# A change to a kernel

A Trainium2 kernel in raw Bass. Each change is traced through the code before it is run; then its result is given, and at the end why.

## The inputs

From the reference program:

~~~python
D_MODEL = 1024
BATCH = 1
SEQ = 512
DEPTH = 1
CTX_LEN = 256
GRID_W = 64
N_MIXERS = 2
EPS = 1e-6
N_MOD = 6
HG_EXPAND = 128
HG_HEADS = D_MODEL // HG_EXPAND
HG_DV = D_MODEL // HG_HEADS
HG_CHUNK = 64
N_HG_PROJ = 5
POOL_WINDOWS = (2, 4, 8, 16)
POOL_GROUPS = len(POOL_WINDOWS)
POOL_GDIM = D_MODEL // POOL_GROUPS
N_EXPERTS = 16
N_EXPERT_GROUPS = 4
EXPERTS_PER_GROUP = N_EXPERTS // N_EXPERT_GROUPS
TOP_K = 2
D_EXPERT = 256
DEPTH_2 = 2
CHUNK = 64
N_CONV_LAYERS = (DEPTH_2 + 1) // 2
N_GDN_LAYERS = DEPTH_2 // 2
CONV_WIDTH = 3
GDN_HEADS = 8
GDN_HEAD_DIM = D_MODEL // GDN_HEADS
GDN_QK_DIM = GDN_HEADS * GDN_HEAD_DIM
GDN_V_DIM = GDN_HEADS * GDN_HEAD_DIM
GDN_CONV_WIDTH = 4
GDN_IN_DIM = 2 * GDN_QK_DIM + 2 * GDN_V_DIM + 2 * GDN_HEADS
N_GROUPS = 8
EXPERTS_PER_GROUP_2 = 8
N_EXPERTS_2 = N_GROUPS * EXPERTS_PER_GROUP_2
D_EXPERT_2 = D_MODEL // 4
D_SHARED = D_MODEL // 2
MOE_BLOCK = 128
NORM_EPS = 1e-6
_drawn_inputs = setup_inputs
def setup_inputs(seed=0):
    out = dict(first_inputs(seed))
    for name, value in second_inputs(seed + 1).items():
        if name != "x":
            out[name + "_2"] = value
    return out
def setup_inputs(seed=0):
    import zlib
    import numpy as np
    out = dict(_drawn_inputs(seed))
    spreads = {}
    factors = {'ctx': 27.267,
     'c_ctx': 6.793,
     'hg_lb_bwd': 2.975,
     'gdn_norm_w_2': 14.11,
     'moe_group_b_2': 5.052,
     'moe_expert_b_2': 5.57,
     'hg_lb_fwd': 4.157}
    for name, (base, spread) in spreads.items():
        noise = np.random.default_rng([zlib.crc32(name.encode()), seed]).standard_normal(out[name].shape)
        drawn = base * np.exp(spread * noise) if base else spread * noise
        out[name] = __import__('jax').numpy.asarray(drawn.astype(out[name].dtype))
    for name, factor in factors.items():
        out[name] = (out[name] * factor).astype(out[name].dtype)
    return out
~~~

## The kernel

This version passes the check below. Parts that the changes do not touch are left out, as marked.

~~~python
F = 1024
NTOK = 512
NCTX = 256
EPS = 1e-6
class Dry:
    def __getattr__(self, name):
        return lambda *a, **k: self
    def __enter__(self):
        return self
    def __exit__(self, *a):
        return False
    def __gt__(self, other):
        return self
class Line:
    def __init__(self, name, sem, marks):
        self.name, self.sem, self.marks = name, sem, marks
    def begin(self, e):
        self.e, self.n, self.passed = e, 0, {}
    def mark(self, *label):
        self.n += 1
        if label:
            self.marks[label] = (self.sem, self.n)
        return self.sem, 1
    def here(self):
        return (self.sem, self.n)
    def end(self, name):
        self.marks["end", name, self.name] = self.here()
    def wait_ge(self, *marks):
        for m in marks:
            if m is not None and m[1] > self.passed.get(m[0], 0):
                self.e.wait_ge(m[0], m[1])
                self.passed[m[0]] = m[1]
    def skip(self, before):
        if before:
            self.e.wait_ge(self.sem, before)
        if self.n > before:
            self.e.sem_inc(self.sem, self.n - before)
class Arrive:
    def __init__(self, sem, marks):
        self.sem, self.marks, self.n = sem, marks, 0
    def next(self, *label):
        self.n += 1
        if label:
            self.marks[label] = (self.sem, 16 * self.n)
        return self.sem, 16
    def skip(self, e, before):
        if before:
            e.wait_ge(self.sem, 16 * before)
        if self.n > before:
            e.sem_inc(self.sem, 16 * (self.n - before))
class Turn:
    def __init__(self, which, held):
        self.which, self.held, self.n = list(which), held, 0
    def take(self, done):
        i = self.which[self.n % len(self.which)]
        self.n += 1
        before, self.held[i] = self.held.get(i), done
        return i, before
def program(nc, I, out):
    import concourse.bass as bass
    from concourse import mybir
    from contextlib import ExitStack
    f32 = mybir.dt.float32
    f32r = mybir.dt.float32r
    bf16 = mybir.dt.bfloat16
    i32 = mybir.dt.int32
    ACT = mybir.ActivationFunctionType
    ALU = mybir.AluOpType
    AX = mybir.AxisListType.X
    ctx = ExitStack()
    ctx.__enter__()
    def sb(name, shape, dt=f32):
        return ctx.enter_context(nc.sbuf_tensor(name, shape, dt))
    def sem(name):
        return ctx.enter_context(nc.semaphore(name))
    RINGN = 8
    second = {}
    AR0 = RINGN * 2048
    for at_, n in ((2048, 2 * 2048), (6 * 2048 + 1024, 1024), (AR0 + 30976, 1024), (2 * 2048, 2 * 2048), (4 * 2048, 4 * 2048), (AR0 + 23040, 2048), (AR0 + 29184, 512), *((AR0 + o, 4096) for o in (6144, 8192, 12288, 16384, 18432, 20480, 27136)),
                   *((AR0 + o, 6144) for o in (0, 17408, 23552))):
        with nc.sbuf_tensor(f"before{at_}", [128, at_], f32):
# ... lines 82 to 87 stand in the diff
    mf = sb("mf", [128, 128])
    mfi, mbi = sb("mfi", [128, 128], i32), sb("mbi", [128, 128], i32)
    mbc, mbsc, idc = (sb(n, [128, 64]) for n in ("mbc", "mbsc", "idc"))
    levc = [sb(f"lev{n}", [128, 64]) for n in (8, 16, 32, 64)]
    smask = sb("smask", [128, 768])
    iota = sb("iota", [128, 128])
    thr = sb("thr", [128, 24])
    epsc = sb("epsc", [128, 2])
    tok1 = sb("tok1", [128, 4])
    tile128 = sb("tile128", [128, 4])
    wrt = sb("wrt", [128, 584])
    cols = sb("cols", [128, 512])
    sc = sb("sc", [128, 24])
    mod1 = sb("mod1", [128, 96])
    mod2 = sb("mod2", [128, 96])
    nrm = sb("nrm", [128, 64])
    small = sb("small", [128, 256])
    lbc = sb("lbc", [128, 80])
    vec = sb("vec", [128, 432])
    PS = ctx.enter_context(nc.psum_tensor("PS", [128, 8, 512], f32))
    def view(off, *shape):
        n = 1
        for s in shape:
            n *= s
        v = ar[:, off:off + n]
        if len(shape) == 1:
            return v
        names = "abcd"[:len(shape)]
        return v.rearrange(f"p ({' '.join(names)}) -> p {' '.join(names)}", **dict(zip(names, shape)))
    def part(off):
        return second[AR0 + off][:, :].rearrange("p (k n) -> p k n", k=8)
    def bc(a, *shape):
        return a.to_broadcast([a.shape[0], *shape])
    marks, bank_of, slot_of, pair_of = {}, {}, {}, {}
    state = {}
# ... lines 123 to 129 stand in the diff
    d_comb = [sem(f"d_comb{i}") for i in range(8)]
    d_over = [[sem(f"d_over{j}_{i}") for i in range(n)] for j, n in enumerate((8, 8, 8))]
    def at(*label):
        m = marks.get(label)
        if m is None and not state["dry"]:
            raise KeyError(label)
        return m
    def fresh(dry):
        state.clear()
        state["dry"] = dry
        state["slots"], state["banks"], state["pairs"] = {}, {}, {}
        state["ring"] = {i: Arrive(s, marks) for i, s in enumerate(d_ring + d_more)}
        state["d"] = {n: Arrive(s, marks) for n, s in d_sem.items()}
        state["comb"] = [Arrive(s, marks) for s in d_comb]
        state["over"] = [[Arrive(s, marks) for s in row] for row in d_over]
    def D(name):
        return state["d"][name]
    def banks(*which):
        return Turn(which, state["banks"])
    def slots(*which):
        return Turn(which, state["slots"])
    def meet(line, name):
        line.wait_ge(*(at("end", name, o) for o in ("pe", "ve", "ac", "gp") if o != line.name), line.here())
    def bank(*label):
        return PS[:, bank_of.get(label, 0), :]
    def take(turn, *label, done=None):
        bank_of[label], before = turn.take(done or ("ev", *label))
        if before:
            P.wait_ge(at(*before))
        return PS[:, bank_of[label], :]
    def mm(o, l, r, st, sp):
        return P.e.matmul(o, l, r, start=st, stop=sp)
    def mm3(o, l, r, st, sp):
        mm(o, l[0], r[0], st, False)
        mm(o, l[1], r[0], False, False)
        return mm(o, l[0], r[1], False, sp)
    def tr(o, i):
        return P.e.transpose(o, i, ident[:, :])
    def act(o, i, f, *label, **kw):
        A.wait_ge(A.here())
        A.e.activation(o, i, f, **kw).then_inc(*A.mark(*label))
    def tables():
        A.e.preload_act_table_set("natural_log_exp_and_others")
    def tt(o, a, b, op, *label):
        V.wait_ge(V.here())
        V.e.tensor_tensor(o, a, b, op).then_inc(*V.mark(*label))
    def ts(o, a, s1, s2, op0, op1, *label):
        V.wait_ge(V.here())
        if s2 is None:
            V.e.tensor_scalar(o, a, s1, None, op0).then_inc(*V.mark(*label))
        else:
            V.e.tensor_scalar(o, a, s1, s2, op0, op1).then_inc(*V.mark(*label))
    def stt(o, a, s, b, op0, op1, *label):
        V.wait_ge(V.here())
        V.e.scalar_tensor_tensor(o, a, s, b, op0, op1).then_inc(*V.mark(*label))
    def red(o, a, op, *label):
        V.wait_ge(V.here())
        V.e.tensor_reduce(o, a, AX, op).then_inc(*V.mark(*label))
    def cp(o, a, *label):
        V.wait_ge(V.here())
        V.e.tensor_copy(o, a).then_inc(*V.mark(*label))
    def recip(o, a, *label):
        V.wait_ge(V.here())
        V.e.reciprocal(o, a).then_inc(*V.mark(*label))
    def gtt(o, a, b, op, *label):
        G.wait_ge(G.here())
        G.e.tensor_tensor(o, a, b, op).then_inc(*G.mark(*label))
    def gcp(o, a, *label):
        G.wait_ge(G.here())
        G.e.tensor_copy(o, a).then_inc(*G.mark(*label))
    def fill(o, v, *label):
        G.wait_ge(G.here())
        G.e.memset(o, v).then_inc(*G.mark(*label))
    def sel(o, i, pattern, base, cm, *label, op=ALU.is_ge, fillv=0.0):
        G.wait_ge(G.here())
# ... lines 205 to 213 stand in the diff
        if before:
            S.wait_ge(at(*before))
        S.e.dma_start(unit(*label, k=k, n=n), src).then_inc(*state["ring"][slot_of[label]].next("ld", *label))
    def cols_of(w, c0):
        return w[:, c0:c0 + 256].rearrange("(k p) n -> p k n", p=128)
    def load2(turn, src, *label):
        load(turn, src, 8, ("lo", *label), *label)
    def pair(*label):
        i = pair_of.get(label, 0)
        return [second[4 * 2048][:, (2 * i + j) * 2048:(2 * i + j + 1) * 2048].rearrange("p (k n) -> p k n", k=8) for j in range(2)]
    def high(done, *label):
        pair_of[label], before = state["pairs"]["turn"].take(done)
        A.wait_ge(at("ld", *label), at(*before) if before else None)
        act(pair(*label)[0], unit(*label), ACT.Copy, "hi", *label)
    def low(*label):
        hi, lo = pair(*label)
        V.wait_ge(at("ld", *label), at("hi", *label))
        tt(lo, unit(*label), hi.bitcast(f32), ALU.subtract, "lo", *label)
    def low_half(f, *label):
        hi, lo = pair(*label)
        c = slice(4 * f, 4 * f + 4)
        V.wait_ge(at("ld", *label), at("hi", *label))
        tt(lo[:, c, :], unit(*label)[:, c, :], hi[:, c, :].bitcast(f32), ALU.subtract, *(("lo", *label) if f else ()))
    def rsqrt(s, n, *label):
        act(s, s, ACT.Ln, scale=1.0 / n, bias=epsc[:, 0:1])
        act(s, s, ACT.Exp, *label, scale=-0.5)
    crep = [view(15104 + 256 * i, 8, 32) for i in range(2)]
    stage = view(16384, 4, 128)
    xl = view(20480, 4, F)
    xc = view(24576, 2, F)
    rows = lambda v: v.rearrange("(r p) -> r p", p=128)
    BM, N1, N2, LF, LB, CC = 0, 48, 56, 64, 80, 96
    STAGED = ((0, BM, rows(I["b_mod"][0])), (0, N1, rows(I["norm1_g"][0])), (0, N2, rows(I["norm2_g"][0])),
              (0, LF, I["hg_lb_fwd"].rearrange("a (r p) -> (a r) p", p=128)),
              (0, LB, I["hg_lb_bwd"].rearrange("a (r p) -> (a r) p", p=128)),
              (0, CC, rows(I["c"][0])), (0, CC + 8, rows(I["c_ctx"])), (0, CC + 16, rows(I["c_2"][0])),
              (1, 0, I["ada_b_2"].rearrange("a (r p) -> (a r) p", p=128)),
              (1, 96, I["conv_w_2"][0].rearrange("a (r p) -> (a r) p", p=128)),
              (2, 0, I["gdn_conv_w_2"][0].rearrange("a (r p) -> (a r) p", p=128)),
              (3, 0, I["norm_w_2"].rearrange("a b (r p) -> (a b r) p", p=128)),
              (3, 64, rows(I["final_g"])), (3, 72, rows(I["gdn_norm_w_2"][0])))
    colA, colB, colC, colD = (cols[:, j * 128:(j + 1) * 128] for j in range(4))
    ROWV, PLACE, ROWS = {}, {}, []
    place = 0
    for name, src in (("gnorm", I["hg_gnorm"][0]), ("rb", I["router_b"]),
                      ("gb0", I["moe_group_b_2"][0]), ("eb0", I["moe_expert_b_2"][0]),
                      ("gb1", I["moe_group_b_2"][1]), ("eb1", I["moe_expert_b_2"][1]),
                      ("alog", I["gdn_a_log_2"][0]), ("dt", I["gdn_dt_bias_2"][0])):
        n = src.shape[0]
        ROWV[name] = vec[:, place:place + n]
        PLACE[name] = place
        ROWS.append((ROWV[name], src))
        place += n
    mrows = [view(15616 + 256 * i, 256) for i in range(2)]
    m1 = mod1[:, :].rearrange("p (f v) -> p f v", v=2)
    m2 = [mod2[:, 48 * i:48 * i + 48] for i in range(2)]
    rs = small[:, 64:80]
    ABS1 = small[:, 0:48]
    hT = view(0, 8, 768)
    nd, la, lbm, lt = (lbc[:, 16 * i:16 * i + 16] for i in range(4))
    y_ds = {ne: nc.dram_tensor(f"y_d{ne}", ((ne + nov) * c_, F), f32, kind="Internal").ap()
            for ne, c_, nov in ((16, 64, 16),)}
    xn_d = nc.dram_tensor("xn_d", (NTOK, F), f32, kind="Internal").ap()
    x_d = nc.dram_tensor("x_d", (NTOK, F), f32, kind="Internal").ap()
    ALL = range(8)
    mb, mbs, *lev = (view(256 + 128 * i, 128) for i in range(6))
    mfull = view(1280, 128)
    ioti = view(0, 128).bitcast(i32)
    def blockmask(o, b):
        v = o[:, :].rearrange("p (j b) -> p j b", b=b)
        sel(v, ones[:, :].rearrange("p (j b) -> p j b", b=b), [[-b, 128 // b], [0, b]], 0, 1)
        sel(v, v, [[b, 128 // b], [0, b]], b - 1, -1)
    def consts_gp():
        fill(ident[:, :], 0.0)
        fill(ones[:, :], 1.0)
        fill(epsc[:, 0:1], EPS)
        fill(epsc[:, 1:2], 128 * EPS, "eps")
        sel(ident[:, :], ident[:, :], [[-1, 128]], 0, 1, "ident", op=ALU.not_equal, fillv=1.0)
        sel(triS[:, :], ones[:, :], [[1, 128]], -1, -1)
        gcp(trib[:, :], triS[:, :])
# ... lines 294 to 328 left out
        which = MODS[n // 24][1]
# ... lines 330 to 356 left out
    def first_sp():
        S.e.dma_start(xc, I["ctx"][0].rearrange("(t p) d -> p t d", p=128)).then_inc(*D("xc").next("ld", "xc"))
        S.e.dma_start(xl, I["x"][0].rearrange("(t p) d -> p t d", p=128)).then_inc(*D("xl").next("ld", "xl"))
        S.wait_ge(at("stage0"))
        for j, r, src in STAGED:
            S.e.dma_start(stage[r:r + src.shape[0], j, :], src).then_inc(*D("stage").next("ld", "stage"))
        turn = slots(*range(8))
        for n in range(8):
            mod_sp(n, turn)
        for o, src in ROWS:
            S.e.dma_start(o, src.partition_broadcast(128)).then_inc(*D("rows").next("ld", "rows"))
    def first_pe():
        turn = state["all"] = banks(0, 1, 2, 4, 5, 6, 7)
# ... lines 370 to 431 left out
        turn = slots(0, 1)
        turn.n = 1
# ... lines 434 to 441 left out
        turn = state["all"]
# ... lines 443 to 533 left out
    hraw = {key: ring[:, o:o + 1024].rearrange("p (k n) -> p k n", k=8)
# ... lines 535 to 540 left out
    def half_sp(key, h, done):
        c0 = {"q": 0, 0: 2 * F, 1: 3 * F}[key] + 128 * h
        S.wait_ge(at(*done))
        S.e.dma_start(hraw[key], w_in[:, c0:c0 + 128].rearrange("(k p) n -> p k n", p=128)).then_inc(*D(f"z{key}" if key != "q" else "zq").next("ld", "h", key, h))
# ... lines 545 to 554 left out
        turn = slots(0, 4)
# ... lines 556 to 595 left out
        turn = state["body"]
# ... lines 597 to 826 left out
        before = None
# ... lines 828 to 968 left out
    def gate_sp():
        turn = slots(0, 1)
# ... lines 971 to 973 left out
        S.wait_ge(at("ps", "g", 3, 1))
        S.e.dma_start(x, I["x"][0].rearrange("(t p) d -> p t d", p=128)).then_inc(*D("x").next("ld", "x"))
        turn = slots(2, 3, 0)
# ... lines 977 to 987 left out
    def gate_pe():
        turn = state["all"]
# ... lines 990 to 1000 left out
        prep_pe(MO[0])
# ... lines 1002 to 1006 left out
    def gate_ve():
# ... lines 1008 to 1035 left out
        for u in range(2):
# ... lines 1037 to 1043 left out
            prep_ve(MO[0], u)
# ... lines 1045 to 1127 left out
    def norm1_ac():
        for t in range(4):
            A.wait_ge(at("x1", t))
            square(x[:, t, :], 4 + t, "sq2", "h", t)
            if t == 3:
                h2T_ac(MO[0], 0)
        for t in range(1, 4):
            h2T_ac(MO[0], t)
    def norm1_ve():
        for t in range(4):
# ... lines 1138 to 1143 left out
            if t == 3:
                h2T_ve(MO[0], 0)
        h2T_ve(MO[0], 1)
        norm_mixed_ve("h", 3)
        for t in (2, 3):
            h2T_ve(MO[0], t)
# ... lines 1150 to 1237 left out
    MO = [Moe(0, "h", 16, abm[0], (I["moe_w_gate"][0], I["moe_w_up"][0], I["moe_w_down"][0]), None, m1[:, 40:48, 0], [I["router_w"]])]
    for i in range(2):
        MO.append(Moe(i + 1, "cg"[i], 64, abm[i + 1], (I["moe_w_gate_2"][i], I["moe_w_up_2"][i], I["moe_w_down_2"][i]),
# ... lines 1241 to 1254 left out
    def overflow(m, line, count, body, *arrivals):
        def rest(j):
            body(m.NS + j)
            if j + 1 < m.NV:
                maybe(line, count > m.G_ * (j + 1), lambda: rest(j + 1), *arrivals)
        j0 = m.NP - m.NS
        maybe(line, count > m.G_ * j0, lambda: rest(j0), *arrivals)
    def router_sp(m):
        if m.i:
            S.wait_ge(at("ps", "L", m.i - 1))
        c = 0
        for src in m.router:
            n = src.shape[1]
            S.e.dma_start(m.wr[:, :, c:c + n], src.rearrange("(p k) n -> p k n", p=128), allow_slow_non_contiguous=True).then_inc(*D(f"router{m.i}").next("router", m.i))
            c += n
    def moe_load(m, turn, n, ws, hs_=None):
# ... lines 1271 to 1276 left out
    def extra_load(m, turn, n, ws):
        S.wait_ge(at("ei", m.i))
        for w in ws:
            for h in range(m.G_):
                src, j = None, m.G_ * (n - m.NS) + h
                if not state["dry"]:
                    e = S.e.value_load(m.eii[0:1, j:j + 1], min_val=0, max_val=m.NE - 1)
                    src = m.weights[w][bass.ds(e, 1)].rearrange("a (p k) n -> p (a k) n", p=128)
                load(turn, src, (8, 8, 2)[w], done_with(m, n, w), "m", m.i, n, w, h)
    def done_with(m, n, w):
        return ("ps", "down", m.i, n) if w == 2 else ("ps", "gu", m.i, n, w)
    def moe_load_more(m, turn, n, count):
        apart = {(0, 0): 8, (0, 1): 11, (1, 0): 13} if m.shared and n == m.NS else {}
        if apart:
            state["slots"][13] = ("ps", "sd", m.i, 3, 1)
        for w in range(3):
            for h in range(m.G_):
                j = m.G_ * (n - m.NS) + h
                wt, k = m.weights[w], (8, 8, 2)[w]
                mine = slots(apart[w, h]) if (w, h) in apart else turn
                arrive = state["ring"][mine.which[mine.n % len(mine.which)]]
                def fetch():
                    src = None
                    if not state["dry"]:
                        e = S.e.value_load(m.eii[0:1, j:j + 1], min_val=0, max_val=m.NE - 1)
                        src = wt[bass.ds(e, 1)].rearrange("a (p k) n -> p (a k) n", p=128)
                    load(mine, src, k, done_with(m, n, w), "m", m.i, n, w, h)
                if h:
                    maybe(S, count > j, fetch, arrive)
                else:
                    fetch()
    SIDE = (1, 2, 1, 2, 2, 1, 2, 1, 0, 2, 2, 2, 2)
    def side_steps(n):
        return SIDE[n] if n < len(SIDE) else 0
    def piece_sp(m, q):
        p, w, h = q // 4, q // 2 % 2, q % 2
        src = m.shared[w][:, 256 * p:256 * p + 256].rearrange("(p h k) n -> p h k n", h=2, k=4)[:, h]
        load(slots(15 + h), src, 4, ("ps", "sh", m.i, p, w, h), "sh", m.i, p, w, h, n=1024)
    def shared_down_sp(m, j):
        load(slots((11, 8)[j]), m.shared[2][256 * j:256 * j + 256, :].rearrange("(k p) n -> p k n", p=128), 2, ("ps", "sd", m.i, 3, 1), "sd", m.i, j)
    def expert_sp(m, turn, n, w, h):
        load(turn, m.weights[w][m.G_ * n + h].rearrange("(p k) n -> p k n", p=128), 8, done_with(m, n, w), "m", m.i, n, w, h)
    def begin_sp(m, turn):
        free = ("ps", "cv", 11, 1) if m.i == 1 else ("ps", "rc", 7, 1)
        state["slots"].update({12: free, 13: free, 14: ("sq2", m.before, 3), 15: m.after, 16: m.after, 9: None, 10: None})
        expert_sp(m, slots(12), 0, 0, 0)
        expert_sp(m, slots(13), 0, 0, 1)
        for w, h in ((0, 2), (0, 3), (1, 0), (1, 1)):
            expert_sp(m, turn, 0, w, h)
        for q in range(2):
            piece_sp(m, q)
        for n, w, h in ((0, 1, 2), (0, 1, 3), (1, 0, 0), (1, 0, 1)):
            expert_sp(m, turn, n, w, h)
        S.wait_ge(at("xn_d", m.i), at("ps", "h2T", m.i, 3, 1))
        expert_sp(m, slots(9), 1, 0, 2)
        expert_sp(m, slots(10), 1, 0, 3)
        expert_sp(m, slots(14), 1, 1, 0)
        for q in range(2, 4):
            piece_sp(m, q)
        for h in range(1, 4):
            expert_sp(m, turn, 1, 1, h)
    def moe_sp(m, turn):
        if m.shared:
            begin_sp(m, turn)
        else:
            moe_load(m, turn, 0, (0, 1))
            moe_load(m, turn, 1, (0, 1))
            state["slots"].update({8: m.after, 9: None, 10: None, 17: ("ps", "L", m.i), 18: ("ps", "L", m.i)})
            S.wait_ge(at("xn_d", m.i), at("ps", "h2T", m.i, 3, 1))
            moe_load(m, slots(9, 10), 0, (2,))
            moe_load(m, slots(17, 18), 2, (0,))
            moe_load(m, slots(8), 2, (1,), (0,))
            moe_load(m, turn, 2, (1,), (1,))
        for n in range(m.NP):
            if m.shared and 2 <= n <= 5:
                piece_sp(m, n + 2)
            if m.shared and n in (6, 8):
                if n == 6:
                    state["slots"][11] = ("tokf2", m.i)
                else:
                    state["slots"][8] = ("ps", "sh", m.i, 1, 1, 1)
                shared_down_sp(m, n // 8)
            if n > 1 or n and m.shared:
                moe_load(m, turn, n - 1, (2,))
            if (0 if m.shared else 1) < n < m.NP - 1:
                moe_load(m, turn, n + 1, (0, 1))
            if n == 4 and m.i < 2:
# ... lines 1364 to 1370 stand in the diff
                S.e.dma_start(out[0, t * 128:(t + 1) * 128, :], x[:, t, :]).then_inc(*D("out").next("out"))
        elif m.shared:
            S.wait_ge(at("ps", "cm", m.i, m.NB - 1, 3, 1))
        else:
            S.wait_ge(at("comb", m.i, 7))
    def turn_pe(m, n):
        turn = state["units"]
        ba, bb = take(turn, "ta", m.i, n), take(turn, "tb", m.i, n)
        P.wait_ge(at("xg", m.i, n))
        for k in range(8):
            i = tr((ba, bb)[k // 4][:, (k % 4) * 128:(k % 4) * 128 + 128], XG[n % 3][:, k * 128:(k + 1) * 128])
        i.then_inc(*P.mark("ps", "turn", m.i, n))
    def gate_up_pe(m, n, between=None):
        turn = state["units"]
        b2 = take(turn, "gu", m.i, n, 0), take(turn, "gu", m.i, n, 1)
        P.wait_ge(at("ev", "ta", m.i, n), at("ev", "tb", m.i, n))
        for w, b in enumerate(b2):
            P.wait_ge(*(at("ld", "m", m.i, n, w, h) for h in range(m.G_)))
            us = [unit("m", m.i, n, w, h) for h in range(m.G_)]
            for k in range(8):
                for h in range(m.G_):
                    i = mm(b[m.hs2[h], 0:256], XGT[n % 2][:, k, m.C * h:m.C * h + m.W], us[h][:, k, :], k == 0, k == 7)
            i.then_inc(*P.mark("ps", "gu", m.i, n, w))
            if between and w == 0:
                next(between, None)
    def hidden_pe(m, n):
        b = take(state["units"], "hid", m.i, n)
        P.wait_ge(at("ev", "gu", m.i, n, 1))
        for f in range(2):
            i = tr(b[:, f * 128:(f + 1) * 128], AA[n % 2][:, f * 128:(f + 1) * 128])
        i.then_inc(*P.mark("ps", "hid", m.i, n))
    def down_pe(m, n):
        turn = state["units"]
        b2 = take(turn, "down", m.i, n, 0), take(turn, "down", m.i, n, 1)
        P.wait_ge(at("ev", "hid", m.i, n), *(at("ld", "m", m.i, n, 2, h) for h in range(m.G_)))
        us = [unit("m", m.i, n, 2, h, k=2) for h in range(m.G_)]
        for f, b in enumerate(b2):
            for k in range(2):
                for h in range(m.G_):
                    i = mm(b[m.hs2[h], :], AT[n % 2][:, k, m.hs2[h]], us[h][:, k, f * 512:(f + 1) * 512], k == 0, k == 1)
            i.then_inc(*P.mark(*(("ps", "down", m.i, n) if f else ("ps", "down0", m.i, n))))
    def combine_pe(m, n):
        P.wait_ge(at("W", m.i, n), at("ev", "down", m.i, n, 1))
        for t in range(4):
            for f in range(2):
                b = take(state["units"], "cm", m.i, n, t, f)
                for j in range(2):
                    i = mm(b, WT[:, 128 * t:128 * t + 128], YP[j][:, 512 * f:512 * f + 512], j == 0, j == 1)
                i.then_inc(*P.mark("ps", "cm", m.i, n, t, f))
    def shared_pe(m):
        turn = state["side"]
        for p in range(2):
            for w in range(2):
                b2 = [take(turn, "sh", m.i, p, w, f) for f in range(2)]
                for h in range(2):
                    u = unit("sh", m.i, p, w, h, k=4, n=1024)
                    P.wait_ge(at("ld", "sh", m.i, p, w, h))
                    for f, b in enumerate(b2):
                        for k in range(4):
                            P.wait_ge(at("h2", m.i, 4 * h + k))
                            i = mm(b, u[:, k, f * 128:(f + 1) * 128], H2T[:, 4 * h + k, :], h + k == 0, h == 1 and k == 3)
                        if f:
                            i.then_inc(*P.mark("ps", "sh", m.i, p, w, h))
                        yield
        for t in range(4):
            for n in range(2):
                b = take(turn, "sd", m.i, t, n)
                P.wait_ge(at("ld", "sd", m.i, 0), at("ld", "sd", m.i, 1), at("ev", "sh", m.i, 1, 1, 1))
                for k in range(4):
                    i = mm(b, SHA[:, k, t * 128:(t + 1) * 128], unit("sd", m.i, k // 2, k=2)[:, k % 2, n * 512:(n + 1) * 512], k == 0, k == 3)
                i.then_inc(*P.mark("ps", "sd", m.i, t, n))
                yield
    BB = [view(o, 8, 128) for o in (24576, 23552, 23552)]
    def prep_pe(m):
        b = take(state["all"], "crow", m.i)
        P.wait_ge(at("bb", m.i), at("router", m.i))
        for k in range(8):
            i = mm(b[:, 0:m.NR], BB[m.i][:, k, :], m.wr[:, k, :], k == 0, k == 7)
        i.then_inc(*P.mark("ps", "crow", m.i))
    def prep_ve(m, step):
# ... lines 1451 to 1495 left out
    def moe_pe(m):
# ... lines 1497 to 1545 left out
        count = count_of(m, P)
# ... lines 1547 to 1556 left out
        overflow(m, P, count, one)
# ... lines 1558 to 1788 left out
    def moe_ve(m):
# ... lines 1790 to 1822 left out
        count = count_of(m, V)
# ... lines 1824 to 1834 left out
        overflow(m, V, count, one)
# ... lines 1836 to 1889 left out
    def moe_ac(m):
# ... lines 1891 to 1924 left out
        count = count_of(m, A)
# ... lines 1926 to 1931 left out
        overflow(m, A, count, one, D("y0"), D("y1"))
# ... lines 1933 to 1952 left out
    def moe_gp(m):
# ... lines 1954 to 1967 left out
        count = count_of(m, G)
        overflow(m, G, count, lambda n: gather_gp(m, n))
# ... lines 1970 to 1997 left out
        turn = slots(0, 1, 2, 3)
# ... lines 1999 to 2003 left out
    def conv_pe():
        turn = state["all"]
        transposed2_pe(XN, "c0", turn, "m0")
        for n, (p, s) in enumerate(TODO):
# ... lines 2008 to 2018 left out
            if n == 2:
                prep_pe(MO[1])
# ... lines 2021 to 2023 left out
    def conv_ve():
        low("cv", 0)
        transposed2_ve(hc2, "c0", abn[0][0], H2T)
        for n in weights_of(CVS, lambda w: low(*w)):
# ... lines 2028 to 2044 left out
            if n == 1:
                prep_ve(MO[1], 0)
            if n == 3:
                prep_ve(MO[1], 1)
# ... lines 2049 to 2053 left out
        add_rows_ve("co", "c", MO[1])
    def conv_ac():
        A.wait_ge(at("ps", "down", 0, MO[0].NB - 1))
# ... lines 2057 to 2077 left out
        add_rows_ac("co", "c", MO[1])
# ... lines 2079 to 2101 left out
    tl, rtl = Place(ar, 30720, 32256), Place(ring, 3 * 2048, 8 * 2048)
# ... lines 2103 to 2124 left out
    graw = [ring[:, 1024 * i:1024 * i + 1024].rearrange("p (k n) -> p k n", k=8) for i in range(2)]
# ... lines 2126 to 2130 left out
        turn = state["all"]
# ... lines 2132 to 2145 left out
    def gates_pe():
        turn = state["all"]
# ... lines 2148 to 2153 left out
        prep_pe(MO[2])
# ... lines 2155 to 2163 left out
    def gates_first_ve():
        V.wait_ge(at("ps", "cm", 1, MO[1].NB - 1, 3, 1), at("passed", 1), V.here())
# ... lines 2166 to 2170 left out
    def gates_ve():
# ... lines 2172 to 2187 left out
        prep_ve(MO[2], 0)
# ... lines 2189 to 2196 left out
        prep_ve(MO[2], 1)
# ... lines 2198 to 2255 left out
    def heads_sp():
        for j, (s, h) in enumerate(GW):
            S.wait_ge(at("lo", "gw", j - 2) if j > 1 else at(*state["slots"][0]))
            c0 = F * s + 128 * h
            S.e.dma_start(graw[j % 2], wi[:, c0:c0 + 128].rearrange("(k p) n -> p k n", p=128)).then_inc(*D(f"z{j % 2}").next("ld", "gw", j))
# ... lines 2261 to 2307 left out
        turn, T = state["sol"], Ts[i % 2]
# ... lines 2309 to 2559 left out
    Sp = [ring[:, 2048 + 1024 * i:3072 + 1024 * i] for i in range(2)]
    Sd = ring[:, 4096:5120]
    vn = [ring[:, 5120 + 512 * i:5632 + 512 * i].rearrange("p (i d) -> p i d", d=128) for i in range(2)]
# ... lines 2563 to 2614 left out
        turn = state["all"] = banks(4, 5, 6, 7, 0, 1, 2, 3)
# ... lines 2616 to 2647 left out
    def chunks_ve():
# ... lines 2649 to 2661 left out
                    else:
                        cp(g2(Sp[1][:, FH[f]]), RB[f], "s", 1, f)
            if n in (1, 2):
                low_half(n - 1, "go", 0)
            if n in (4, 6):
                low_half(n // 2 - 2, "go", 1)
            if n in (2, 4, 6):
                summed_ve(n // 2 - 1)
            if n in (3, 5, 7):
                scaled_ve(n // 2 - 1)
        for i in range(4):
            out_turn_ve(0, i)
        for i in range(4):
            out_low_ve(0, i)
        summed_ve(3)
        scaled_ve(3)
        for i in range(5):
            if i < 4:
                out_turn_ve(1, i)
            if i:
                out_low_ve(1, i - 1)
        V.wait_ge(at("ev", "grow", 1))
        for u in range(2):
            low("go", u + 2)
            rows_ve("go", u)
        V.wait_ge(at("ld", "x2"))
        add_rows_ve("go", "g", MO[2])
    def chunks_ac():
        state["pairs"]["turn"] = Turn((0, 1), {})
        for n in range(8):
            for f in range(2):
                A.wait_ge(at("ps", "rc", n, f))
                act(oR[:, n, 2 * f:2 * f + 2, :], RC[f][:, 0:256].rearrange("p (j d) -> p j d", d=128), ACT.Copy, "ev", "rc", n, f)
            if n in (0, 3):
                high(("ps", "go", n // 3, 1), "go", n // 3)
            if n % 2:
                A.wait_ge(at("hsr", n // 2 - 1) if n > 1 else None)
                act(osq, oR[:, n - 1:n + 1, :, :].rearrange("p n i d -> p (n i) d"), ACT.Square, "osq", n // 2)
            if n in (2, 4, 6):
                A.wait_ge(at("hsr", n // 2 - 1))
                rsqrt(oss[:, 4 * n - 8:4 * n], 128, "hso", n // 2 - 1)
        for i in range(4):
            out_turn_ac(0, i)
        A.wait_ge(at("hsr", 3))
        rsqrt(oss[:, 24:32], 128, "hso", 3)
        row_ac(GROW, "grow")
        for i in range(4):
            out_turn_ac(1, i)
        for u in range(2):
            high(("ps", "go", u + 2, 1), "go", u + 2)
            rows_ac("go", u)
        add_rows_ac("go", "g", MO[2])
    def chunks_gp():
        for n in range(1, 7):
            for f in range(2):
                G.wait_ge(at("s", n, f))
                gtt(s3(Sd[:, FH[f]]), s3(Sp[n % 2][:, FH[f]]), bc(decs[:, 4 * f:4 * f + 4, n:n + 1], 4, 128), ALU.mult, "sd", n, f)
        G.wait_ge(at("ps", "rb", 6, 1))
        row_gp(gts[1][0], DIAG, "grow")
    def gdn_sp():
        S.e.dma_start(WBA[:, :, 0:16], wi[:, 4096:4112].rearrange("(k p) n -> p k n", p=128), allow_slow_non_contiguous=True).then_inc(*D("wba").next("ld", "wba"))
        state["before gdn"] = [state["slots"][s_] for s_ in (1, 2)]
        heads_sp()
        w_out = I["gdn_out_w_2"][0]
        state["slots"][0] = ("lo", "gw", 31)
        load2(slots(0), cols_of(w_out, 0), "go", 0)
        S.wait_ge(*(at("end", "heads", o) for o in ("pe", "ve", "ac", "gp")))
        state["slots"][3] = None
        turn = slots(3, 0)
        for u in range(1, 4):
            load2(turn, cols_of(w_out, 256 * u), "go", u)
        S.wait_ge(at("lo", "oT2", 1, 3))
        S.e.dma_start(x, x_d.rearrange("(t p) d -> p t d", p=128)).then_inc(*D("x2").next("ld", "x2"))
        state["slots"].update({s_: ("ps", "rc", 7, 1) for s_ in (1, 2)})
        state["slots"].update({s_: ("ps", "go", 3, 1) for s_ in (4, 5, 6, 7)})
    def sync(e):
        S.begin(e)
        first_sp()
        router_sp(MO[0])
        value_sp()
# ... lines 2742 to 2752 stand in the diff
        value_pe()
        hgrn_pe()
        gate_pe()
        moe_pe(MO[0])
        conv_pe()
        moe_pe(MO[1])
        heads_pe()
        chunks_pe()
        moe_pe(MO[2])
    def vector(e):
        V.begin(e)
        first_ve()
        value_ve()
        hgrn_ve()
        gate_ve()
        norm1_ve()
        moe_ve(MO[0])
        conv_ve()
        moe_ve(MO[1])
        heads_ve()
        chunks_ve()
        moe_ve(MO[2])
    def scalar(e):
        A.begin(e)
        first_ac()
        value_ac()
        hgrn_ac()
        gate_ac()
        norm1_ac()
        moe_ac(MO[0])
        conv_ac()
        moe_ac(MO[1])
        heads_ac()
        chunks_ac()
        moe_ac(MO[2])
        e.wait_ge(d_sem["out"], 16 * D("out").n)
    def gpsimd(e):
        G.begin(e)
        consts_gp()
        value_gp()
        hgrn_gp()
        gate_gp()
        moe_gp(MO[0])
        conv_gp()
        moe_gp(MO[1])
        heads_gp()
        chunks_gp()
        moe_gp(MO[2])
    fresh(True)
    for engine in (sync, tensor, vector, scalar, gpsimd):
        engine(Dry())
    fresh(False)
    block = ctx.enter_context(nc.Block())
    block.sync(sync)
    block.tensor(tensor)
    block.vector(vector)
    block.gpsimd(gpsimd)
    block.scalar(scalar)
    ctx.close()
_INS = ["x", "c", "ctx", "c_ctx", "w_mod", "b_mod", "norm1_g", "norm2_g", "hg_w_in", "hg_lb_fwd", "hg_lb_bwd",
        "hg_gnorm", "hg_w_out", "router_w", "router_b", "moe_w_gate", "moe_w_up", "moe_w_down", "final_g", "c_2",
        "ada_w_2", "ada_b_2", "norm_w_2", "conv_in_w_2", "conv_w_2", "conv_out_w_2", "gdn_in_w_2", "gdn_conv_w_2",
        "gdn_a_log_2", "gdn_dt_bias_2", "gdn_norm_w_2", "gdn_out_w_2", "moe_group_w_2", "moe_group_b_2",
        "moe_expert_w_2", "moe_expert_b_2", "moe_w_gate_2", "moe_w_up_2", "moe_w_down_2", "shared_w_gate_2",
        "shared_w_up_2", "shared_w_down_2", "shared_gate_w_2"]
def kernel(**inputs):
    import numpy as np
# ... lines 2820 to 2826 stand in the diff
        arrays[f"in_{name}"] = a
        aps[name] = nc.dram_tensor(f"in_{name}", a.shape, mybir.dt.from_np(a.dtype), kind="ExternalInput").ap()
    out = nc.dram_tensor("out_0", (1, NTOK, F), mybir.dt.float32, kind="ExternalOutput").ap()
    program(nc, aps, out)
    r = run_bass_kernel_spmd(nc, [arrays], core_ids=[0])
    return r.results[0]["out_0"]
~~~

## The check

Each version is built for the chip and then run in the instruction-level simulator with its race detector on. The run must end, and the outputs must be finite and agree with the reference within bounds. A version can fail by a data race, a semaphore race, a deadlock, NaN or inf, wrong values, a read of memory that it has not written, or a refusal by the build. The simulator fills memory that was never written with NaN and refuses most reads of bytes that still belong to an earlier tile.

## Change 1, to the kernel above

~~~diff
--- before.py
+++ after.py
@@ -82,6 +82,7 @@
             with nc.sbuf_tensor(f"second{at_}", [128, n], f32r) as second[at_]:
                 pass
     ring = sb("ring", [128, RINGN * 2048])
+    spare = sb("spare", [128, 2048])
     ar = sb("arena", [128, 32256])
     ident, ones, triS, b64 = (sb(n, [128, 128]) for n in ("ident", "ones", "triS", "b64"))
     trib, onesb = (sb(n, [128, 128], bf16) for n in ("trib", "onesb"))
@@ -123,7 +124,7 @@
     P, V, A, G = (Line(n, sem(n + "_done"), marks) for n in ("pe", "ve", "ac", "gp"))
     S = Line("sp", None, marks)
     d_ring = [sem(f"d_ring{i}") for i in range(8)]
-    d_more = [sem(f"d_more{i}") for i in range(11)]
+    d_more = [sem(f"d_more{i}") for i in range(12)]
     names_of_loads = ("xc", "xl", "stage", "rows", "z0", "z1", "zq", "x", "wba", "x2", "router0", "router1", "router2",
                       "xn_d0", "xn_d1", "xn_d2", "y0", "y1", "xg0", "xg1", "xg2", "x_d", "out", "zero", "ab_d", "abp")
     d_sem = {n: sem("d_" + n) for n in names_of_loads}
@@ -205,9 +206,10 @@
         G.e.affine_select(out=o, in_=i, pattern=pattern, compare_op=op, fill=fillv,
                           base=base, channel_multiplier=cm).then_inc(*G.mark(*label))
     EXTRA = {8: 14336, 9: 4096, 10: 6144, 11: 29768, 12: 23040, 13: 27136, 14: 25088, 15: 14336, 16: 15360, 17: 8192, 18: 10240}
+    SPARE = 19
     def unit(*label, k=8, n=2048):
         s = slot_of.get(label, 0)
-        a = ring[:, s * 2048:s * 2048 + n] if s < RINGN else view(EXTRA[s], n)
+        a = ring[:, s * 2048:s * 2048 + n] if s < RINGN else spare[:, 0:n] if s == SPARE else view(EXTRA[s], n)
         return a.rearrange("p (k n) -> p k n", k=k)
     def load(turn, src, k, done, *label, n=2048):
         slot_of[label], before = turn.take(done)
@@ -1364,7 +1366,7 @@
                 router_sp(MO[m.i + 1])
         count = count_of(m, S)
         moe_load(m, turn, m.NP - 1, (2,))
-        overflow(m, S, count, lambda n: moe_load_more(m, turn, n, count), *(state["ring"][i] for i in (*range(8), *((8, 11, 13) if m.shared else ()))))
+        overflow(m, S, count, lambda n: moe_load_more(m, turn, n, count), *(state["ring"][i] for i in (*range(8), SPARE, *((8, 11, 13) if m.shared else ()))))
         if m.i == 2:
             for t in range(4):
                 S.wait_ge(at("x", "m2", t))
@@ -2742,11 +2744,11 @@
         hgrn_sp()
         gate_sp()
         state["slots"].update({s: ("ps", "wo", 3, 1) for s in (4, 5, 6, 7)})
-        moe_sp(MO[0], slots(4, 5, 6, 7, 0, 1, 2, 3))
+        moe_sp(MO[0], slots(SPARE, 4, 5, 6, 7, 0, 1, 2, 3))
         conv_sp()
-        moe_sp(MO[1], slots(0, 1, 2, 3, 4, 5, 6, 7))
+        moe_sp(MO[1], slots(SPARE, 0, 1, 2, 3, 4, 5, 6, 7))
         gdn_sp()
-        moe_sp(MO[2], slots(1, 2, 3, 0, 4, 5, 6, 7))
+        moe_sp(MO[2], slots(SPARE, 1, 2, 3, 0, 4, 5, 6, 7))
     def tensor(e):
         P.begin(e)
         first_pe()
@@ -2820,7 +2822,7 @@
     import concourse.bacc as bacc
     from concourse import mybir
     from concourse.bass_utils import run_bass_kernel_spmd
-    nc = bacc.Bacc("TRN2", target_bir_lowering=False, num_devices=1)
+    nc = bacc.Bacc("TRN2", target_bir_lowering=False, num_devices=1, dynamic_dma_scratch_size=8192)
     arrays, aps = {}, {}
     for name in _INS:
         a = np.ascontiguousarray(inputs[name])
~~~

### Trace

1. The hunks, in the diff's order.
 - `spare = sb("spare", [128, 2048])` is allocated between `ring` and `ar`: 8192 bytes per partition.
 - `d_more` goes from 11 to 12 semaphores, so `state["ring"]` gains index 19.
 - `SPARE = 19`, and `unit` maps slot 19 to `spare[:, 0:n]`.
 - The arrivals passed to `overflow` on the sync line gain `SPARE`.
 - The three `moe_sp` turns have nine slots, with `SPARE` first.
 - `dynamic_dma_scratch_size=8192` is passed to `bacc.Bacc`.

2. Space. Is there room?
 - `ring` is 8*2048*4 = 65536 bytes and `ar` is 32256*4 = 129024, together 194560.
 - The small tensors: four `ident`-like 2048, `trib`/`onesb` 512, `mf` 512, `mfi`/`mbi` 1024, `mbc`/`mbsc`/`idc` 768, `levc` 1024, `smask` 3072, `iota` 512, `thr` 96, `epsc` 8, `tok1` 16, `tile128` 16, `wrt` 2336, `cols` 2048, `sc` 96, `mod1` and `mod2` 768, `nrm` 256, `small` 1024, `lbc` 320, `vec` 1728. The sum is 18184.
 - Before the change: 212744 bytes, against about 212,800; under 100 remain.
 - After: 220936. By the Trainium skill's SBUF page, trn2 has 224 KiB active per partition with a 16 KiB descriptor scratch carved out. With the scratch at 8 KiB the limit is 8192 higher, and again under 100 remain. Rounding `epsc`, `tok1` and `tile128` up to 32 bytes costs 56. The sum fits if the argument shrinks the carveout as its name says.

3. Smaller scratch. Could descriptors overflow it? It serves descriptors built on the GpSimd queue. The gathers that use that queue are in left-out lines, so this stays open and carries no weight.

4. Semaphore index. `enumerate(d_ring + d_more)` now gives 8 + 12 = 20 entries, 0 to 19, so `state["ring"][19]` exists and belongs to slot 19 alone. Each load does `.then_inc(*state["ring"][slot_of[label]].next(...))`, so the +16 steps on that semaphore belong to one buffer. `Turn.take` returns the previous label, and `S.wait_ge(at(*before))` precedes the next DMA. Two loads in flight on it are excluded when the previous holder's PE mark has been waited for.

5. First trip of the new turn. In `moe_sp(MO[0], ...)`, slot 19 is absent from `state["slots"]`, so `before` is None and the first load starts unguarded. Through the name `spare`, nothing earlier touches those bytes. The held label then carries into `MO[1]` and `MO[2]` in the shared dict `state["slots"]`. When an overflow body is skipped, `Arrive.skip` must cover slot 19, and `SPARE` in the arrivals tuple does that. The read side also goes through `unit`, where `s == SPARE` is tested before `EXTRA[s]`, so `EXTRA` needs no entry 19. By these names the ring change is coherent.

6. Address layout. Do other tensors depend on `ar` coming directly after `ring`? The loop before `ring` opens `before{at_}` of `at_` floats and, inside it, `second{at_}`. Both are closed again, so `second[at_]` is a handle fixed at float `at_` from the base. Then `ring` takes floats 0 to 16383. `AR0 = RINGN * 2048` = 16384 is unchanged. Previously `ar` began at 16384, so `second[AR0 + off]` lay exactly on `view(off, ...)`; `part(off)` returns that handle.

7. After the change `spare` takes floats 16384 to 18431 and `ar` begins at 18432. `AR0` was not raised, and the `second` handles precede the insertion. Hence `part(off)` covers arena floats off - 2048 onward. Numbers:
 - `second[AR0 + 0]`, 6144 floats: all of `spare` and arena 0 to 4095.
 - `second[AR0 + 17408]`, 6144 floats: arena 15360 to 21503 instead of 17408 to 23551.
 - `second[AR0 + 23552]`, 6144 floats: arena 21504 to 27647 instead of 23552 to 29695.
 - `second[AR0 + 6144]`, 4096 floats: arena 4096 to 8191.
 The ring handles (`second[4 * 2048]` used by `pair`, and the others below 16384) stay right.

8. Does the shift matter if each f32r buffer is written and read only through its handle? The data would stay consistent, but the bytes now belong to other views. Arena 15360 to 21503 contains `crep[1]` (15360 to 15615), both `mrows` (15616 to 16127), `stage` (16384 to 16895) and the first 1024 floats of `xl` (20480 on). The old range met `xl` but none of `crep`, `mrows` or `stage`. Arena 21504 to 27647 now covers `xl` from 21504, all of `xc`, and slot 14's 25088 to 27135, plus 512 floats of slot 13. The windows also meet the views behind slots 9 (4096), 10 (6144), 17 (8192), 18 (10240) and 12 (23040), filled by DMA.

9. Are the new overlaps ordered? Every wait is by label: `load` waits only for the slot's own `before`, and an `act` or `tt` waits only for its own line and the marks named at its call. No general address tracking exists in `Line` or `Turn`. For example, `begin_sp` loads slots 9 and 10 after `at("xn_d", m.i)` and the `h2T` mark, chosen for arena 4096 to 8191. A handle nominally at 6144 or 8192 now covers parts of that range, with no wait added. Consumers of each `part` are in left-out lines, so the exact first pair cannot be named.

10. Could the shift be harmless? It would need each displaced window to be dead on every engine throughout its use, across about fifteen handles in an arena reused through the whole kernel. No printed line provides this. Where waits happen to order the accesses, a live operand is still overwritten.

11. Weighing. Space, the semaphore count, skip arithmetic and slot turnover hold on the printed lines. The fault is the unchanged `AR0` with `spare` placed ahead of `ar`, certain on every schedule. Displaced writes meet neighbours that their waits do not order, which a race detector should report during the run, before the output comparison. Ordered corruption is the second possibility, since the exact consumers are unseen. The forecast is a data race.

Verdict before the run: it fails with a data race (chance of passing: 4 in 100).

### Result

The version failed with a data race.

~~~text
RaceCondition: Single-core race (core 0)
WRITE(second33792) without proper synchronization with prior op WRITE(arena) which is Pool instruction #57, but this WRITE is only synchronized with Pool instructions through #56.
Prior Instruction I-28821 :  PL Memset wait:S[gp_done]>=51 out=[dt.float32@arena_set+16384:[[32256, 128], [1, 1024]]] mode=Const constant=0  update:S[gp_done]++1
Current Instruction I-29600 : ACT Activation wait:S[ac_done]>=25 out=[dt.float32r@second33792_set+768:[[6144, 128], [1, 768]]] in=[dt.float32@arena_set+768:[[32256, 128], [1, 768]], 0, 1, 0] func=ActivationFunctionType.Copy  update:S[ac_done]++1
~~~

## Trying a fix

Steps 7 and 8 found it. The ACT write at `second33792` + 768 is float 34560, meant for arena 18176; with `ar` starting at 18432 it covers arena 16128 to 16895. Pool's memset writes arena 16384 to 17407, overlapping from 16384. `spare` must follow `ar`.

~~~diff
--- before.py
+++ after.py
@@ -83,6 +83,6 @@
                 pass
     ring = sb("ring", [128, RINGN * 2048])
+    ar = sb("arena", [128, 32256])
     spare = sb("spare", [128, 2048])
-    ar = sb("arena", [128, 32256])
     ident, ones, triS, b64 = (sb(n, [128, 128]) for n in ("ident", "ones", "triS", "b64"))
     trib, onesb = (sb(n, [128, 128], bf16) for n in ("trib", "onesb"))
~~~

`ar` begins at float 16384 again, so every `second[AR0 + off]` lies on `view(off, ...)`. `spare` takes floats 48640 to 50687, past the last handle's end at 48384. The space total is unchanged and already built. Remaining risks are the nine-slot rotation, whose slot 19 has its own semaphore, held label and skip, left-out waits tuned to the old slot order, and the 8192-byte descriptor scratch. These look smaller than the cured fault. Chance of passing: 80 in 100.

The patched version passed the check.

The run confirms the repair. It cures the fault: `ar` is back under its handles, no wait is added, and `SPARE`, the nine-slot turns and the 8192-byte scratch all stay. The try says "`spare` must follow `ar`". That is one cure; by the printed lines, adding 2048 to `AR0` would also realign them, which was not run. No run tested the scratch hunk alone. The patched version was not run on a chip.

## Why change 1 failed

The rule comes from the code. `AR0 = RINGN * 2048` and the handles fixed by `before{at_}` are right only while `arena` starts at the float that `AR0` names.

Before the change the same Activation write lay at arena 18176 to 18943, clear of the memset, so no order between the two was needed.

On a chip. The Trainium skill's architecture overview calls the engines independent and unsynchronized access to the same memory a real hazard, and the overlap is in real bytes. Which write lands last, and whether other shifted windows spoil live data, is not run.

The trace in hindsight. The forecast was right, by the true cause. Steps 6 and 7 decided it.

One count is off. Step 10 says "about fifteen handles"; the tuple holds 13 entries at `AR0` or above.

Step 9 could not name the first pair, as consumers are left out; the message supplies it. Step 8's `stage` floats, 16384 to 16895, are exactly the 512 shared.

The patched version keeps the same allocations in another order and the 8192 scratch, so step 2's "if" about space is settled for the build, and steps 4 and 5 on slot 19 for the simulator. Step 3's doubt about descriptor scratch on a chip is not run.

To carry over. When a tensor is inserted into an allocation list, check every handle whose address was fixed earlier by a constant offset, as `AR0` does here, and recompute where the moved tensor's views now lie against it.
